# A change to a kernel

A Trainium2 kernel in raw Bass. Each change is traced through the code before it is run; then its result is given, and at the end why.

## The inputs

From the reference program:

~~~python
D_MODEL = 2048
BATCH = 1
SEQ = 256
DEPTH = 2
HEAD_DIM = 128
MLA_HEADS = 4
MLA_Q_LORA = 512
MLA_KV_LORA = 256
MLA_NOPE = 128
MLA_ROPE = 64
MLA_V = 128
FOX_HEADS = 4
NSA_HEADS = 8
NSA_KV_GROUPS = 2
NSA_GQA = NSA_HEADS // NSA_KV_GROUPS
NSA_CMP_LEN = 32
NSA_CMP_STRIDE = 16
NSA_CMP_HIDDEN = 512
NSA_SLC_BLOCK = 64
NSA_TOPK = 16
NSA_WINDOW = 512
NSA_SLC_Q_BLOCK = 64
W_MLA = MLA_HEADS * MLA_V
W_FOX = FOX_HEADS * HEAD_DIM
W_NSA = NSA_HEADS * HEAD_DIM
D_MIX = W_MLA + W_FOX + W_NSA
NSA_KV = NSA_KV_GROUPS * HEAD_DIM
IN_SPLITS = (MLA_Q_LORA, MLA_KV_LORA, MLA_ROPE,
             W_FOX, W_FOX, W_FOX, FOX_HEADS,
             W_NSA, NSA_KV, NSA_KV, NSA_KV, NSA_KV, NSA_KV, NSA_KV, 3 * NSA_HEADS)
IN_COLS = sum(IN_SPLITS)
Q_BLOCK = 128
ROPE_THETA = 500000.0
PARTIAL_ROT = HEAD_DIM // 4
D_FF = 4 * D_MODEL
MAX_POS_OFFSET = 1024
EPS = 1e-6
NEG = -1e30
BIG = 1e30
kernel_name = 'hybrid_mla_fox_nsa_block'
f32 = jnp.float32
~~~

The reference program's inputs, by name, type and shape:

~~~text
x: float32 [1, 256, 2048]
c: float32 [1, 2048]
positions: int32 [1, 256]
ada_w: float32 [2, 2048, 12288]
ada_b: float32 [2, 12288]
norm_mix: float32 [2, 2048]
norm_mlp: float32 [2, 2048]
w_in: float32 [2, 2048, 4956]
fox_b_f: float32 [2, 4]
mla_q_norm: float32 [2, 512]
mla_w_uq: float32 [2, 512, 768]
mla_kv_norm: float32 [2, 256]
mla_w_ukv: float32 [2, 256, 1024]
nsa_pos_k: float32 [2, 32, 128]
nsa_pos_v: float32 [2, 32, 128]
nsa_cmp_k_w1: float32 [2, 4096, 512]
nsa_cmp_k_w2: float32 [2, 512, 128]
nsa_cmp_v_w1: float32 [2, 4096, 512]
nsa_cmp_v_w2: float32 [2, 512, 128]
out_norm: float32 [2, 2048]
w_out: float32 [2, 2048, 2048]
mlp_w1: float32 [2, 2048, 8192]
mlp_w2: float32 [2, 8192, 2048]
final_norm: float32 [2048]
~~~

## The kernel

This version passes the check below. Parts that the changes do not touch are left out, as marked.

~~~python
import numpy as np
from contextlib import ExitStack
import concourse.bass as bass
from concourse import mybir
F32 = mybir.dt.float32
F32R = mybir.dt.float32r
I32 = mybir.dt.int32
ALU = mybir.AluOpType
ACT = mybir.ActivationFunctionType
AX = mybir.AxisListType
P = 128
D = 2048
SEQ = 256
LAYERS = 2
KT = D // P
FF = 4 * D
EPS = 1e-6
NEG = -1e30
MLA_SCALE = (128 + 64) ** -0.5
HEAD_SCALE = 128 ** -0.5
THETA = 500000.0
TWO_PI = 2 * np.pi
CHUNKS = {
# ... lines 24 to 31 left out
ORDER = []
# ... lines 33 to 42 left out
FRONT = len(ORDER)
assert FRONT == 158 and ORDER.count("cw1") == 32, FRONT
OUT_KT = [0, 2, 8, 10, 12, 14, 4, 6]
OUT_SPLIT = {0: "omla0", 2: "omla1", 4: "ofox0", 6: "ofox1", 8: "onsa0", 10: "onsa1", 12: "onsa2", 14: "onsa3"}
SUPERS = 4
MLP_LEN = SUPERS * 64
LAYER = FRONT + MLP_LEN
RING, RAW = 4, 7
ALL = LAYERS * LAYER
def mlp_order():
    out = []
    for b in range(4):
        for ch in range(3):
            out += [(0, ch)] * 2
    out += [(0, ch) for ch in range(3, 8) for p in range(8)]
    return out + [(s, ch) for s in range(1, SUPERS) for ch in range(8) for p in range(8)]
PIECES = []
# ... lines 60 to 65 left out
def acc_of(chunk):
    return CHUNKS[chunk][3] if type(chunk) is str else (8 * chunk[0] + chunk[1] + 1) % 3
LAST_PIECE, ACC_USE = {}, {}
# ... lines 69 to 74 left out
UNITS = [("mla", h) for h in range(4)] + [("slc", 7), ("win", 7)] + \
        [("slc", 0), ("slc", 1), ("slc", 2), ("win", 0), ("win", 1), ("win", 2)] + \
        [("slc", h) for h in range(3, 7)] + [("win", h) for h in range(3, 7)] + [("fox", h) for h in range(4)]
NU = len(UNITS)
UNIT_NO = {u: i for i, u in enumerate(UNITS)}
SLOTS = [0, 1, 2, 3, 4, 5, None, None] + list(range(6, 20)) + [None, None] + list(range(20, 24)) + [None, None]
SLOT_AT = [62, 65, 68, 71, 74, 77, 80, 83] + [95, 97, 99, 101, 103, 105, 109, 110, 112, 113, 114, 115, 117, 118] + \
          [120, 121] + [128, 129, 131, 133, 135, 137]
assert len(SLOTS) == len(SLOT_AT)
NQ_T = {0: "nqa0", 1: "nqa0", 2: "nqa1", 3: "nqb0", 4: "nqb0", 5: "nqb1", 6: "nqb1", 7: "nq7"}
PE_PRE, PE_POST, SIDE = {}, {}, {}
T_NO, T_BANK = {}, {}
ADA_BLOCKS = []
def side(Q, step, prio):
    SIDE.setdefault(Q, []).append((prio, len(SIDE[Q]), step))
def t_step(l, at, name, side_at, bank=0, prio=2, pre=False):
    (PE_PRE if pre else PE_POST).setdefault(at, []).append(("T", l, name))
    T_BANK[l, name] = bank
    side(side_at, ("T", l, name), prio)
def spread(n, first, last, skip=()):
    at = [q for q in range(first, last + 1) if q not in skip]
    return [at[(i * len(at)) // n] for i in range(n)]
def ada_block(l, kind, b, at):
    block = len(ADA_BLOCKS)
    ADA_BLOCKS.append((l, kind, b))
    for i, q in enumerate(at):
        if q is not None:
            side(q, ("ada", 16 * block + i), 5)
    return block
# ... lines 104 to 122 left out
for l in range(LAYERS):
    F = l * LAYER
    M = F + FRONT
# ... lines 126 to 169 left out
    def block_at(la, kind, b, first, last, name):
        at = spread(16, first, last, cw1_at)
        ada_block(la, kind, b, at)
        if name:
            if name in ("adaM1", "adaM2"):
                steps.append((at[-1] - F, name))
            else:
                steps.append((at[-1] - F, name + "a"))
                steps.append((at[-1] - F + (3 if kind == "M" or b == 0 else 1), name + "b"))
# ... lines 179 to 220 left out
    for (s, j), at in u_t.items():
# ... lines 222 to 236 left out
        at = spread(16, M + first, M + last, range(M - 3, M + 3))
# ... lines 238 to 259 left out
BORDERS = [FRONT, LAYER, LAYER + FRONT, ALL]
HALF_NO = {(0, "wo3"): 1, (0, (SUPERS - 1, 7)): 2, (1, "wo3"): 3, (1, (SUPERS - 1, 7)): 4}
PACKS = 2
T_COUNT = [PACKS, 0]
# ... lines 264 to 270 left out
SPLIT_KINDS = ("n1_", "n2_", "cq0", "cq1", "ckv0", "kcT", "vcT", "ofox", "omla", "onsa", "u0_", "u1_", "u2_", "u3_")
SPLIT_NO, X_NO, RESIDUALS = {}, {}, 0
# ... lines 273 to 288 left out
DVE_ORDER = [("ada", n) for n in range(16)] + DVE_ORDER
assert [n for k, n in DVE_ORDER if k == "ada"] == list(range(16 * len(ADA_BLOCKS))), "tiles out of order"
TILES = 16 * len(ADA_BLOCKS)
FIRST_RING = 8
FIRST_TILES = 64
BLOCK_NO = {b: i for i, b in enumerate(ADA_BLOCKS)}
def ada_of(l, name):
    if name[:4] == "next":
        return BLOCK_NO[1, name[4], int(name[5])]
    if name[:3] == "ada":
        return BLOCK_NO[l, name[3], int(name[4])]
    return BLOCK_NO[l, "H", int(name[3]) // 2]
COLUMNS_NO = {}
# ... lines 302 to 304 left out
ADA_LAST = {}
# ... lines 306 to 311 left out
DVE_AT = {e: i for i, e in enumerate(DVE_ORDER)}
LOADS = []
IN_RING = [e for e in DVE_ORDER if e[0] == "lo" or e[1] >= FIRST_TILES]
RING_NO = {e: i for i, e in enumerate(IN_RING)}
# ... lines 316 to 325 left out
Y_SLOT, Y_NO, Y_BEFORE = {}, {}, {}
# ... lines 327 to 340 left out
Y_LAST_T = {"cq": "cq1", "ckv": "kr", "kc": "kcT", "vc": "ks", "uq0": "uq0r", "uq1": "uq1r", "vs": "kw", "kv0": "k0",
            "kv1": "k1", "nqa": "nqa1", "nqb": "nqb1", "fq": "fq1", "fk": "fk1"}
Y_LAST_SPLIT = {"cq": "cq1", "ckv": "ckv0"}
# ... lines 344 to 348 left out
RMS = [(0, "n1", None)]
# ... lines 350 to 352 left out
GAINS = 54
G_MIX, G_MLP, G_OUT, G_Q, G_KV = 0, 16, 32, 48, 52
def trunk(nc, x, c, positions, inv_freq, ada_w, ada_b, norm_mix, norm_mlp, w_in, fox_b_f, mla_q_norm, mla_w_uq,
          mla_kv_norm, mla_w_ukv, nsa_pos_k, nsa_pos_v, cmp_k_w1, cmp_k_w2, cmp_v_w1, cmp_v_w2,
          out_norm, w_out, mlp_w1, mlp_w2, final_norm, out):
    with ExitStack() as ctx:
        def sb(name, shape, dt=F32):
            return ctx.enter_context(nc.sbuf_tensor(name, shape, dt))
        def sem(name):
            return ctx.enter_context(nc.semaphore(name))
        X = sb("X", [P, 2, D])
# ... lines 364 to 367 left out
        ada_acc = sb("ada_acc", [P, 1024])
        ybuf = sb("ybuf", [P, 2, 2, 512])
        arena = sb("arena", [P, 12544])
        ident, ones, causal = sb("ident", [P, P]), sb("ones", [P, P]), sb("causal", [P, P])
        gcols = sb("gcols", [P, LAYERS * GAINS + KT])
        bcols = sb("bcols", [P, LAYERS, 96])
        posT = sb("posT", [P, LAYERS, 2, 32])
        ada_A, ada_M = sb("ada_A", [P, 2, 16]), sb("ada_M", [P, 2, 16])
        scale_A, scale_M, gate_cols = sb("scale_A", [P, KT]), sb("scale_M", [P, KT]), sb("gate_cols", [P, KT])
        silu_c = sb("silu_c", [P, KT])
        cos, sin = sb("cos", [P, 2, 32]), sb("sin", [P, 2, 32])
        rope_a, rope_b = sb("rope_a", [P, P]), sb("rope_b", [P, P])
        halves = sb("halves", [8, 2])
        fbias = sb("fbias", [P, LAYERS, 4])
        cmask = sb("cmask", [P, 2, 16])
        any_ok = sb("any_ok", [P, 2])
        Rsel = sb("Rsel", [32, P])
        I2 = sb("I2", [64, 32])
        bmask = sb("bmask", [P, 8])
        small = sb("small", [P, 176])
        ss, ms, rstd, mhalf = small[:, 0:2], small[:, 2:4], small[:, 4:6], small[:, 6:8]
        pos_f = small[:, 8:10]
# ... lines 390 to 395 left out
        gates = small[:, 64:112].rearrange("p (m h r) -> p m h r", m=2, h=8)
        cmx, csum = small[:, 112:128], small[:, 128:144]
        ss4 = small[:, 144:152].rearrange("p (m j) -> p m j", m=2)
        asum = small[:, 164:172]
        lf8 = small[:, 112:128].rearrange("p (m r) -> p m r", m=2)
        SS = {name: small[:, 152 + 2 * i:154 + 2 * i] for i, name in enumerate(("cq", "ckv", "omla", "onsa", "ofox"))}
        def area(at, n):
            return arena[:, at:at + n]
        MQ, O_MLA = area(0, 1024).rearrange("p (h t) -> p h t", h=4), area(0, 1024).rearrange("p (h m n) -> p h m n", h=4, m=2)
        MQR, MKR = area(1024, 512).rearrange("p (a t) -> p a t", a=2), area(1536, 256)
        junk_mla = area(1024, 512).rearrange("p (h n) -> p h n", h=4)
        cs, cpt = area(1024, 256), area(1280, 256).rearrange("p (m q) -> p m q", m=2)
        tri, cum, vcmp = area(1024, 128), arena[0:8, 1536:1792], arena[0:32, 1792:1920]
        MK = area(1792, 1024).rearrange("p (h t) -> p h t", h=4)
        hpre, hid = arena[0:64, 1792:2304], area(2304, 128).rearrange("p (j r) -> p j r", j=4)
        hx, ht, kcmp = area(2432, 128), area(2560, 128), area(2688, 32)
        FK = area(1792, 1024).rearrange("p (h t) -> p h t", h=4)
        MV = area(2816, 1024).rearrange("p (m n) -> p m n", m=2)
        VBD = area(2816, 1024).rearrange("p (h n) -> p h n", h=8)
        FV = area(2816, 1024).rearrange("p (m n) -> p m n", m=2)
        GTM = area(1792, 2048)
        KS, KW = (area(3840 + 512 * i, 512).rearrange("p (g t) -> p g t", g=2) for i in range(2))
        VS, VW = (area(4864 + 512 * i, 512).rearrange("p (m n) -> p m n", m=2) for i in range(2))
        junk_o = [area(3840, 1024), area(4864, 1024)]
        decay_k = [arena[0:8, 4352 + 1024 * (hh // 2) + 256 * (hh % 2):4608 + 1024 * (hh // 2) + 256 * (hh % 2)]
                   for hh in range(4)]
        NQ = area(5888, 2048).rearrange("p (h t) -> p h t", h=8)
        GTA, FNB = area(5888, 2048), area(5888, 2048)
        blk = area(7936, 1024).rearrange("p (l r) -> p l r", l=32)
        ONSA = area(7936, 2048).rearrange("p (h m n) -> p h m n", h=8, m=2)
        ONSA_T = area(7936, 2048).rearrange("p (h t) -> p h t", h=8)
        Pb, PTb = (area(9984 + 768 * i, 768).rearrange("p (u n) -> p u n", u=2) for i in range(2))
        junk = [area(9984, 512), area(10496, 512)]
        cw2 = [area(11520 + 512 * j, 512).rearrange("p (j n) -> p j n", j=4) for j in range(2)]
        FQ, O_FOX = area(11520, 1024).rearrange("p (h t) -> p h t", h=4), area(11520, 1024).rearrange("p (h m n) -> p h m n", h=4, m=2)
        first_raw = area(0, FIRST_RING * 1024).rearrange("p (r n) -> p r n", r=FIRST_RING)
        uflat = [uT_hi[:, :, :].rearrange("p k t -> p (k t)"), uT_lo[:, :, :].rearrange("p k t -> p (k t)")]
        BLK = [u[:, 1536:1536 + 33 * 64] for u in uflat]
        rows = ybuf[:, :, :, :].rearrange("p b m n -> p (b m) n")[:, :, 0:P]
        c_rows = ybuf[0:KT, 0, 0, P:2 * P]
        pair = ctx.enter_context(nc.psum_tensor("pair", [P, 2, 512], F32))
        acc = [ctx.enter_context(nc.psum_tensor(f"acc{i}", [P, 2, 512], F32)) for i in range(2)] + [pair]
        bank_S = pair[:, 0, :].rearrange("p (a t) -> p a t", a=4)
        bank_PT = pair[:, 1, :].rearrange("p (a t) -> p a t", a=4)
        bank_T = ctx.enter_context(nc.psum_tensor("bank_T", [P, 2, SEQ], F32))
        bank_O = ctx.enter_context(nc.psum_tensor("bank_O", [P, 2, SEQ], F32))
        BANKS = [bank_T, bank_O]
        FLAT = [b[:, :, :].rearrange("p a t -> p (a t)") for b in BANKS]
# ... lines 444 to 449 left out
        t_full, t_free = [sem("t_full"), sem("o_full")], [sem("t_free"), sem("o_free")]
# ... lines 451 to 456 left out
        fz, fe, fl, fmin, decay_done = sem("fz"), sem("fe"), sem("fl"), sem("fmin"), sem("decay_done")
# ... lines 458 to 470 left out
        def t_no(l, name):
            return T_NO[l, name]
        def t_is_free(l, name):
            return t_free[T_BANK[l, name]], T_NO[l, name] + 1
        def t_is_full(l, name):
            return t_full[T_BANK[l, name]], T_NO[l, name] + 1
        def chunk_done(l, chunk):
            return LAST_PIECE[l, chunk] + 1
        def acc_out(l, chunk):
            return acc_free[acc_of(chunk)], ACC_USE[l, chunk] + 1
        def split_value(l, name):
            return SPLIT_NO[l, name] + 1
        def y_value(l, name):
            return y_full[Y_SLOT[l, name]], Y_NO[l, name] + 1
        def y_slot(l, name):
            return ybuf[:, Y_SLOT[l, name]]
        def y_half(l, name, t):
            return ybuf[:, Y_SLOT[l, name], :, 256 * t:256 * t + 256]
        def rms_no(l, name, m=None):
            return RMS.index((l, name, m))
        def sums_no(l, name):
            return 10 * l + 2 * ("cq", "ckv", "omla", "onsa", "ofox").index(name) + 2
        def quarter(l, name):
            m = "ab".index(name[3])
            return ybuf[:, Y_SLOT[l, f"{name[:2]}y0{name[3]}"], m, :].rearrange("p (k t) -> p k t", k=4)
        def gains(l, at, n):
            return gcols[:, l * GAINS + at:l * GAINS + at + n]
        def unit(l, u):
            return l * NU + u + 1
        def free_y(eng, l, name):
            before = Y_BEFORE[l, name]
            if before is not None and before[0] == l and before[1] in Y_LAST_T:
                eng.wait_ge(*t_is_full(l, Y_LAST_T[before[1]]))
                if before[1] in Y_LAST_SPLIT:
                    eng.wait_ge(split_done, split_value(l, Y_LAST_SPLIT[before[1]]))
# ... lines 506 to 508 left out
            def slot_free(what, n):
                i = RING_NO[what, n]
                if i >= RAW:
                    before, k = IN_RING[i - RAW]
                    sp.wait_ge(lo_done if before == "lo" else ada_used, k + 1)
                return i % RAW
# ... lines 515 to 564 left out
            def link(ins):
                nonlocal n
                n += 1
                ins.then_inc(pool_own, 1)
                pool.wait_ge(pool_own, n)
            def select(out_, fill, base, pattern, mult, op=ALU.is_ge):
                link(gp.affine_select(out=out_, in_=out_, compare_op=op, fill=fill, base=base, pattern=pattern,
                                      channel_multiplier=mult))
# ... lines 573 to 610 left out
        def _(act):
# ... lines 612 to 614 left out
            act.dma_start(X[:, :, :], x_dram).then_inc(x_landed, 16)
            act.wait_ge(t_free[0], 1)
            a.activation(silu_c[:], gcols[:, LAYERS * GAINS:], ACT.Exp, scale=-1.0).then_inc(silu_e, 1)
            for l in range(LAYERS):
# ... lines 619 to 626 left out
            def hi(Q, n):
                i = RING_NO["lo", Q]
                act.wait_ge(raw_landed[i % RAW], 16 * (i // RAW + 1))
                if Q >= RING:
                    act.wait_ge(piece_used, Q - RING + 1)
                a.activation(w_hi[:, Q % RING, :, 0:n], w_raw[:, i % RAW, :, 0:n], ACT.Copy).then_inc(hi_done, 1)
            def x_squares(k, j, halves=(0, 1)):
                if k:
                    act.wait_ge(x_squared, 8 * k + 2 * j + halves[0])
                for m in halves:
                    a.activation(junk[m], X[:, m, 512 * j:512 * j + 512], ACT.Square, accum_out=ss4[:, m, j:j + 1]
                                 ).then_inc(x_squared, 1)
            def squares(l, name, srcs, junks):
                for m in range(2):
                    if junks[0] is junks[1] and m:
                        act.wait_ge(sumsq, sums_no(l, name) - 1)
                    a.activation(junks[m], srcs[m], ACT.Square, accum_out=SS[name][:, m:m + 1]).then_inc(sumsq, 1)
            def split_hi(l, name, v, dst, scales, shifts=None):
                bank, free = T_BANK[l, name], t_free[T_BANK[l, name]]
                act.wait_ge(*t_is_full(l, name))
                for k in range(2):
                    if shifts is None:
                        ins = a.activation(v[:, k, :], BANKS[bank][:, k, :], ACT.Copy, scale=scales[:, k:k + 1])
                    else:
                        ins = a.activation(v[:, k, :], BANKS[bank][:, k, :], ACT.Identity, scale=scales[:, k:k + 1],
                                           bias=shifts[:, k:k + 1])
                ins.then_inc(free, 1)
                act.wait_ge(*t_is_free(l, name))
                a.activation(dst, v, ACT.Copy).then_inc(v_hi, 1)
            def split_hi_quarter(l, name):
# ... lines 657 to 663 left out
                for half in range(2):
# ... lines 665 to 674 left out
                    a.activation(hT_hi[:, 2 * half:2 * half + 2, P * m:P * m + P], v[:, 2 * half:2 * half + 2, :], ACT.Copy
                                 ).then_inc(v_hi, 1)
            def turn_out(l, name, dst, n, scale=1.0):
                act.wait_ge(*t_is_full(l, name))
                a.activation(dst, FLAT[0][:, 0:n], ACT.Copy, scale=scale).then_inc(t_free[0], 1)
            def flat(ap):
                return ap.rearrange("p a t -> p (a t)")
            def t_out(l, name):
# ... lines 683 to 688 left out
                elif name in ("fk0", "fk1"):
                    j = int(name[-1])
                    turn_out(l, name, flat(FK[:, 2 * j:2 * j + 2, :]), 512)
                elif name in ("uq0n", "uq1n"):
                    j = int(name[2])
                    turn_out(l, name, flat(MQ[:, 2 * j:2 * j + 2, :]), 512, MLA_SCALE)
                elif name in ("uq0r", "uq1r"):
                    turn_out(l, name, MQR[:, int(name[2]), :], SEQ, MLA_SCALE)
                elif name in ("k0", "k1"):
                    j = int(name[-1])
                    turn_out(l, name, flat(MK[:, 2 * j:2 * j + 2, :]), 512)
                elif name == "kr":
                    turn_out(l, name, MKR, SEQ)
                elif name == "ks":
                    turn_out(l, name, flat(KS), 512)
                elif name == "kw":
                    turn_out(l, name, flat(KW), 512)
                elif name in ("cq0", "cq1"):
                    j = int(name[-1])
                    split_hi(l, name, y_half(l, "cq", j), uT_hi[:, 2 * j:2 * j + 2, :], gains(l, G_Q + 2 * j, 2))
                elif name == "ckv0":
                    split_hi(l, name, y_half(l, "ckv", 0), uT_hi[:, 4:6, :], gains(l, G_KV, 2))
                elif name in ("kcT", "vcT"):
                    j = ("kcT", "vcT").index(name)
# ... lines 713 to 747 left out
                elif name[0] == "u" and name[2] == "_":
                    s, t = int(name[1]), int(name[3:])
                    v = y_half(l, (s, t // 2), t % 2)
                    act.wait_ge(*t_is_full(l, name))
                    a.activation(v, BANKS[T_BANK[l, name]][:, :, :], ACT.Square).then_inc(t_free[T_BANK[l, name]], 1)
                    act.wait_ge(*t_is_free(l, name))
                    a.activation(uT_hi[:, 2 * t:2 * t + 2, :], v, ACT.Copy).then_inc(v_hi, 1)
            def relu(l, s, j):
                act.wait_ge(piece_used, chunk_done(l, (s, j)))
                if j == 0 and s:
                    act.wait_ge(x_done, X_NO[l, (s - 1, 7)])
                if j >= 2:
                    act.wait_ge(split_done, split_value(l, f"u{s}_{2 * j - 3}"))
                a.activation(y_slot(l, (s, j)), acc[acc_of((s, j))][:, :, :], ACT.Relu
                             ).then_inc(y_full[Y_SLOT[l, (s, j)]], 1)
                act.wait_ge(*y_value(l, (s, j)))
                act.sem_inc(acc_free[acc_of((s, j))], 1)
            def slot(l, s):
                b = SLOTS[s - 1] if s >= 1 else None
                if b is not None:
                    act.wait_ge(s_pt, unit(l, b))
                    a.activation(PTb[:, b % 2, :], bank_PT[:, 0:3, :].rearrange("p a t -> p (a t)"), ACT.Copy
                                 ).then_inc(s_ptev, 1)
            def exps(l, s):
                u = SLOTS[s]
                if u is not None:
                    act.wait_ge(s_max, unit(l, u))
                    a.activation(Pb[:, u % 2, 0:128], bank_S[:, 0, :], ACT.Exp, bias=nmax[:, u % 4, 0:1],
                                 accum_out=psums[:, u % 4, 0:1])
                    a.activation(Pb[:, u % 2, 128:384], bank_S[:, 1:3, :].rearrange("p a t -> p (a t)"), ACT.Exp,
                                 bias=nmax[:, u % 4, 1:2], accum_out=psums[:, u % 4, 1:2]).then_inc(s_exp, 1)
# ... lines 779 to 840 left out
            def hidden(l, j):
                act.wait_ge(piece_used, cw1_done(l, j))
                if j:
                    act.wait_ge(*t_is_full(l, "hid0"))
                    a.activation(hpre, acc[1][0:64, 1, :], ACT.Copy).then_inc(acc_free[1], 1)
                else:
                    a.activation(hpre, acc[1][0:64, 0, :], ACT.Copy).then_inc(hpre_done, 1)
            def cw1_done(l, j):
                at = [Q for Q in range(l * LAYER, l * LAYER + FRONT) if PIECES[Q][1] == "cw1"]
                return at[16 * j + 15] + 1
            def bias_rows(l):
                act.wait_ge(s_pv, unit(l, UNIT_NO["fox", 3]))
                act.dma_start(GTM, ada_b[l:l + 1, 5 * D:6 * D].broadcast_to([P, D])).then_inc(bias_landed, 16)
            def fill_first(j):
                free_y(act, 0, f"n1y{j}")
                act.wait_ge(rstd_done, rms_no(0, "n1") + 1)
                y = y_slot(0, f"n1y{j}")
                for m in range(2):
                    ins = a.activation(y[:, m, :], X[:, m, 512 * j:512 * j + 512], ACT.Copy, scale=rstd[:, m:m + 1])
                ins.then_inc(y_full[Y_SLOT[0, f"n1y{j}"]], 1)
            def result(m):
                act.wait_ge(rstd_done, rms_no(LAYERS, "n1", m) + 1)
                act.wait_ge(gain_done, 2)
                for j in range(2):
                    xs = X[:, m, 512 * j:512 * j + 512]
                    a.activation(xs, xs, ACT.Copy, scale=rstd[:, m:m + 1]).then_inc(out_act, 1)
# ... lines 867 to 915 left out
            act.dma_start(rope_b[:, 0:2].bitcast(I32), positions.rearrange("a (m p) -> p (a m)", p=P),
                          allow_slow_non_contiguous=True).then_inc(loaded, 16)
            act.dma_start(rope_b[:, 32:64], inv_freq.broadcast_to([P, 32])).then_inc(loaded, 16)
            act.dma_start(fbias[:, :, :].rearrange("p l h -> p (l h)"),
# ... lines 920 to 934 left out
        def _(dve):
# ... lines 936 to 938 left out
            def link(ins):
                nonlocal own
                own += 1
                ins.then_inc(dve_own, 1)
                dve.wait_ge(dve_own, own)
            def bc(ap, axis, n):
                ap = ap.unsqueeze(axis)
                shape = list(ap.shape)
                shape[axis] = n
                return ap.broadcast_to(shape)
            dve.wait_ge(t_full[0], 1)
            v.tensor_copy(gcols[:, LAYERS * GAINS:], FLAT[0][:, 0:KT]).then_inc(t_free[0], 1)
            dve.wait_ge(silu_e, 1)
            link(v.tensor_scalar_add(silu_c[:], silu_c[:], 1.0))
            link(v.reciprocal(silu_c[:], silu_c[:]))
            link(v.tensor_tensor(silu_c[:], silu_c[:], gcols[:, LAYERS * GAINS:], ALU.mult))
            def columns():
                dve.wait_ge(t_full[0], 2)
                n = LAYERS * GAINS
                v.tensor_copy(gcols[:, 0:n], FLAT[0][:, 0:n])
                v.tensor_copy(bcols[:, :, :].rearrange("p l c -> p (l c)"), FLAT[0][:, n:n + 192])
                v.tensor_copy(posT[:].rearrange("p l k s -> p (l k s)"), FLAT[0][:, n + 192:n + 192 + P]
                              ).then_inc(t_free[0], 1)
            def angles():
                dve.wait_ge(loaded, 48)
# ... lines 964 to 970 left out
                MAGIC = 1.5 * 2 ** 23
# ... lines 972 to 1008 left out
            def ada_columns(l, name):
                la, kind, b = ADA_BLOCKS[ada_of(l, name)]
                sums = FLAT[0][:, 0:8]
                if name[-1] in "ab":
                    half = "ab".index(name[-1])
                    dve.wait_ge(*t_is_full(l, name))
                    v.tensor_reduce(asum[:, 4 * half:4 * half + 4], FLAT[0].rearrange("p (k t) -> p k t", k=4), AX.X,
                                    ALU.add).then_inc(t_free[0], 1)
                    if half == 0:
                        return
# ... lines 1019 to 1028 left out
                else:
                    dve.wait_ge(*t_is_full(l, name))
                    v.tensor_tensor(*add).then_inc(t_free[0], 1)
                    dve.wait_ge(*t_is_free(l, name))
                v.scalar_tensor_tensor(mul[:, 4 * b:4 * b + 4], cols[:, 1, 4 * b:4 * b + 4], 1.0,
                                       gains(la, at + 4 * b, 4), ALU.add, ALU.mult).then_inc(columns_done, 1)
            def mean_square(l, name, width, sums):
                v.tensor_scalar(ms, sums, 1.0 / width, EPS, ALU.mult, ALU.add).then_inc(meansq, 1)
                dve.wait_ge(rstd_done, rms_no(l, name) + 1)
            def norm(l, name, m=None):
                k = 2 * l + (name == "n2")
                dve.wait_ge(x_squared, 8 * k + (7 if m == 0 else 8))
                cols = slice(0, 2) if m is None else slice(m, m + 1)
                link(v.tensor_reduce(ss[:, cols], ss4[:, cols, :], AX.X, ALU.add))
                v.tensor_scalar(ms[:, cols], ss[:, cols], 1.0 / D, EPS, ALU.mult, ALU.add).then_inc(meansq, 1)
                if k:
                    dve.wait_ge(rstd_done, rms_no(l, name, m) + 1)
            def gain(j):
                dve.wait_ge(x_squared, 16 * LAYERS + 2 * j + 2)
                if j == 0:
                    dve.wait_ge(fn_landed, 16)
                xs = X[:, :, 512 * j:512 * j + 512]
                v.tensor_tensor(xs, xs, bc(FNB[:, 512 * j:512 * j + 512], 1, 2), ALU.mult).then_inc(gain_done, 1)
            def result(m):
                dve.wait_ge(gain_done, 3)
                xs = X[:, m, 1024:1536]
                v.tensor_scalar(xs, xs, rstd[:, m:m + 1], None, ALU.mult).then_inc(out_dve, 1)
                xs = X[:, m, 1536:2048]
                v.scalar_tensor_tensor(xs, xs, rstd[:, m:m + 1], FNB[:, 1536:2048], ALU.mult, ALU.mult
                                       ).then_inc(out_dve, 1)
            def fill(l, which, j, half=None):
                name = f"{which}y{j}" + ("" if half is None else "ab"[half])
                free_y(dve, l, name)
                y = y_slot(l, name)
                for m in range(2) if half is None else (half,):
                    ins = v.tensor_scalar(y[:, m, :], X[:, m, 512 * j:512 * j + 512], rstd[:, m:m + 1], None, ALU.mult)
                ins.then_inc(y_full[Y_SLOT[l, name]], 1)
            def lo(Q, n):
                dve.wait_ge(hi_done, Q + 1)
                v.tensor_tensor(w_lo[:, Q % RING, :, 0:n], w_raw[:, RING_NO["lo", Q] % RAW, :, 0:n],
                                w_hi[:, Q % RING, :, 0:n].bitcast(F32), ALU.subtract).then_inc(lo_done, 1)
            def rope(x1, x2, cs_, sn_, ta, tb):
                v.tensor_tensor(ta, x1, sn_, ALU.mult)
                v.tensor_tensor(tb, x2, sn_, ALU.mult)
                v.tensor_tensor(x1, x1, cs_, ALU.mult)
                link(v.tensor_tensor(x2, x2, cs_, ALU.mult))
                v.tensor_tensor(x1, x1, tb, ALU.subtract)
                return v.tensor_tensor(x2, x2, ta, ALU.add)
            def rope_heads(y, col, heads):
                hv = y[:, :, col:col + 128 * heads].rearrange("p m (h d) -> p m h d", h=heads)
                n = 2 * heads * 16
                ta = rope_a[:, 0:n].rearrange("p (m h f) -> p m h f", m=2, h=heads)
                tb = rope_b[:, 0:n].rearrange("p (m h f) -> p m h f", m=2, h=heads)
                cs_, sn_ = bc(cos[:, :, 0:32:2], 2, heads), bc(sin[:, :, 0:32:2], 2, heads)
                return rope(hv[:, :, :, 0:16], hv[:, :, :, 16:32], cs_, sn_, ta, tb)
            def scaled(l, name, width):
                y = y_slot(l, name)
                dve.wait_ge(sumsq, sums_no(l, name))
                mean_square(l, name, width, SS[name])
                for m in range(2):
                    last = v.tensor_scalar(y[:, m, 0:width], y[:, m, 0:width], rstd[:, m:m + 1], None, ALU.mult)
                return last
            def evac(l, name):
# ... lines 1092 to 1097 left out
                if name in ("cq", "ckv", "kc", "vc", "nqb"):
                    dve.wait_ge(*acc_out(l, name))
                    if name == "cq":
                        scaled(l, name, 512).then_inc(full, 1)
                    elif name == "ckv":
                        if l == 0:
                            dve.wait_ge(trig_done, 1)
                        ta = rope_a[:, 0:64].rearrange("p (m f) -> p m f", m=2)
                        tb = rope_b[:, 0:64].rearrange("p (m f) -> p m f", m=2)
                        link(rope(y[:, :, 256:288], y[:, :, 288:320], cos[:], sin[:], ta, tb))
                        v.tensor_copy(y[:, :, 320:384], y[:, :, 256:320])
                        scaled(l, name, 256).then_inc(full, 1)
                    elif name == "kc":
                        rope_heads(y, 0, 3).then_inc(full, 1)
                    elif name == "vc":
                        rope_heads(y, 256, 2).then_inc(full, 1)
                    else:
                        rope_heads(y, 0, 4).then_inc(full, 1)
                    return
                if name == "vs":
# ... lines 1118 to 1131 left out
                if name == "nqa":
                    v.tensor_copy(y[:, :, 0:384], a_[:, :, 4:388])
                    v.tensor_tensor(lfa, a_[:, :, 0:4], bc(fbias[:, l, :], 1, 2), ALU.add).then_inc(done, 1)
                    dve.wait_ge(*acc_out(l, name))
                    v.tensor_scalar(lf, lfa, -1.0, None, ALU.mult)
# ... lines 1137 to 1144 left out
            def residual(l, chunk, j, m=None):
# ... lines 1146 to 1166 left out
                else:
                    ins.then_inc(free, 1)
                    dve.wait_ge(*acc_out(l, chunk))
                v.tensor_tensor(xs, xs, tmp, ALU.add).then_inc(x_done, 1)
            def split(l, name, v_, dst_lo, hi_src):
                dve.wait_ge(v_hi, split_value(l, name))
                v.tensor_tensor(dst_lo, v_, hi_src.bitcast(F32), ALU.subtract).then_inc(split_done, 1)
            def t_out(l, name):
# ... lines 1175 to 1179 left out
                elif name in ("kcT", "vcT"):
# ... lines 1181 to 1186 left out
                    for half in range(2):
                        src = bank_T[:, :, 16 * half:16 * half + 240].rearrange("p g (n s) -> p s g n", s=16)
                        pe_ = posT[:, l, j, 16 * half:16 * half + 16]
                        for gi in range(2):
                            ins = v.tensor_tensor(b4[:, 16 * half:16 * half + 16, gi, 0:15], src[:, :, gi, :],
                                                  bc(pe_, 2, 15), ALU.add)
                    ins.then_inc(t_free[0], 1)
                    dve.wait_ge(v_hi, split_value(l, name))
                    B = BLK[j][:, 0:2048].rearrange("p (s r) -> p s r", s=32)
# ... lines 1196 to 1212 left out
                    ada_columns(l, name)
                elif name[:3] == "gtm":
                    j = int(name[3])
                    gate = GTM[:, 512 * j:512 * j + 512]
                    dve.wait_ge(*t_is_full(l, name))
                    dve.wait_ge(bias_landed, 16 * l + 16)
                    v.tensor_tensor(gate, gate, FLAT[T_BANK[l, name]], ALU.add).then_inc(t_free[T_BANK[l, name]], 1)
                elif name == "cum":
                    dve.wait_ge(*t_is_full(l, name))
                    v.tensor_copy(cum, bank_T[0:8, 0, :]).then_inc(t_free[0], 1)
                elif name in ("hid0", "hid1"):
                    j = int(name[-1])
                    dve.wait_ge(*t_is_full(l, name))
                    v.tensor_copy(hx, FLAT[0][:, 0:128]).then_inc(t_free[0], 1)
                    dve.wait_ge(*t_is_free(l, name))
                    link(v.tensor_tensor(ht, hx, hx, ALU.mult))
                    link(v.tensor_scalar(ht, ht, 0.044715, 1.0, ALU.mult, ALU.add))
                    v.tensor_tensor(ht, ht, hx, ALU.mult).then_inc(gelu_in, 1)
                    dve.wait_ge(gelu_t, l * 2 + j + 1)
                    link(v.tensor_scalar(ht, ht, 1.0, 0.5, ALU.add, ALU.mult))
                    v.tensor_tensor(hid.rearrange("p j r -> p (j r)"), ht, hx, ALU.mult).then_inc(hid_done, 1)
                elif name == "kcmp":
                    dve.wait_ge(*t_is_full(l, name))
                    v.tensor_copy(kcmp, FLAT[0][:, 0:32]).then_inc(t_free[0], 1)
                elif name == "vcmp":
                    dve.wait_ge(*t_is_full(l, name))
                    v.tensor_copy(vcmp, FLAT[0][0:32, 0:128]).then_inc(t_free[0], 1)
                elif name == "vrep":
                    dve.wait_ge(*t_is_full(l, name))
                    v.tensor_tensor(VBD, bc(FLAT[0][:, 0:128], 1, 8), bc(bmask[:], 2, 128), ALU.mult
                                    ).then_inc(t_free[0], 1)
                elif name == "csc":
                    dve.wait_ge(*t_is_full(l, name))
                    c4 = cs.rearrange("p (m h n) -> p m h n", m=2, h=8)
                    c3 = cs.rearrange("p (r n) -> p r n", n=16)
                    v.tensor_tensor(c4, FLAT[0][:, 0:256].rearrange("p (m h n) -> p m h n", m=2, h=8),
                                    bc(cmask[:], 2, 8), ALU.add).then_inc(t_free[0], 1)
                    dve.wait_ge(*t_is_free(l, name))
                    link(v.tensor_reduce(cmx, c3, AX.X, ALU.max))
# ... lines 1252 to 1259 left out
                elif name[:2] == "co":
# ... lines 1261 to 1264 left out
                    o = ONSA[:, 4 * half:4 * half + 4, m, :]
                    v.tensor_tensor(o, o, FLAT[0].rearrange("p (h n) -> p h n", h=4), ALU.add).then_inc(t_free[0], 1)
                elif name[0] == "u" and name[2] == "_":
                    s, t = int(name[1]), int(name[3:])
# ... lines 1269 to 1271 left out
            def diagonals(l, j):
                if j == 0:
                    dve.wait_ge(*t_is_full(l, "fq1"))
                if j >= 2:
                    dve.wait_ge(*t_is_full(l, f"gta{j - 2}"))
                for k in range(4):
                    ins = v.tensor_scalar(ybuf[:, 1, j % 2, 128 * k:128 * k + 128], ident[:],
                                          gate_cols[:, 4 * j + k:4 * j + k + 1], None, ALU.mult)
                ins.then_inc(diag_done, 1)
            def decay(l):
                for h in range(4):
                    v.tensor_scalar(decay_k[h], cum, ident[0:8, 4 + h:5 + h], ident[0:8, h:h + 1], ALU.mult, ALU.add)
                v.tensor_scalar(cum, cum, halves[:, 0:1], halves[:, 1:2], ALU.mult, ALU.add).then_inc(decay_done, 1)
            def norm_o(l, name):
                o, width = {"ofox": (O_FOX, 512), "omla": (O_MLA, 512), "onsa": (ONSA, 1024)}[name]
                dve.wait_ge(sumsq, sums_no(l, name))
                mean_square(l, name, width, SS[name])
                for m in range(2):
                    ins = v.tensor_scalar(o[:, :, m, :], o[:, :, m, :], rstd[:, m:m + 1], None, ALU.mult)
                ins.then_inc(o_ready, 1)
            def slot(l, s):
                nonlocal heads_out
# ... lines 1294 to 1310 left out
                if u is not None:
# ... lines 1312 to 1314 left out
                    v.tensor_reduce(nmax[:, u % 4, 1:2], bank_S[:, 1:3, :].rearrange("p a t -> p (a t)"), AX.X,
                                    ALU.max, negate=True).then_inc(s_max, 1)
            def after(Q):
                for step in SIDE.get(Q, []):
# ... lines 1319 to 1368 left out
        def _(pe):
            pe.wait_ge(consts, 1)
            pe.wait_ge(c_landed, 16)
            pe.transpose(FLAT[0][:, 0:KT], c_rows, ident[0:KT, 0:KT]).then_inc(t_full[0], 1)
            pe.wait_ge(packed, 16 * 8 * LAYERS)
            pe.wait_ge(t_free[0], 1)
            o = 0
            for n, count in enumerate((LAYERS * GAINS, 96, 96, P)):
# ... lines 1377 to 1380 left out
            def t_begin(l, name):
                bank, n = T_BANK[l, name], T_NO[l, name]
                if n:
                    pe.wait_ge(t_free[bank], n)
                return BANKS[bank], FLAT[bank], t_full[bank]
            def turn(l, name, blocks, ready):
                bank, flat_, full = t_begin(l, name)
                pe.wait_ge(*ready)
                for k, halves in enumerate(blocks):
                    for m in range(2):
                        mm = pe.transpose(bank[:, k, P * m:P * m + P], halves[m], ident[:])
                mm.then_inc(full, 1)
            def from_y(l, name, cols):
                y = y_slot(l, name)
                return [[y[:, m, c0:c0 + P] for m in range(2)] for c0 in cols]
            Y_SOURCE = {"nqa0": ("nqa", (0, 128)), "nqa1": ("nqa", (256,)), "fq0": ("fq", (0, 128)),
                        "fq1": ("fq", (256, 384)), "fk0": ("fk", (0, 128)), "fk1": ("fk", (256, 384)),
                        "cq0": ("cq", (0, 128)), "cq1": ("cq", (256, 384)), "ckv0": ("ckv", (0, 128)),
                        "kr": ("ckv", (256,)), "nqb0": ("nqb", (0, 128)), "nqb1": ("nqb", (256, 384)),
                        "uq0n": ("uq0", (0, 128)), "uq0r": ("uq0", (256,)), "nq7": ("kc", (0,)),
                        "kcT": ("kc", (128, 256)), "uq1n": ("uq1", (0, 128)), "uq1r": ("uq1", (256,)),
                        "vcT": ("vc", (0, 128)), "ks": ("vc", (256, 384)), "k0": ("kv0", (0, 128)),
                        "kw": ("vs", (0, 128)), "k1": ("kv1", (0, 128))}
            def t_in(l, name):
                if name[:3] in ("n1_", "n2_") and name[3] in "ab":
                    bank, flat_, full = t_begin(l, name)
                    yn, m = f"{name[:2]}y0{name[3]}", "ab".index(name[3])
                    pe.wait_ge(*y_value(l, yn))
                    for k in range(4):
                        mm = pe.transpose(flat_[:, P * k:P * k + P], y_slot(l, yn)[:, m, P * k:P * k + P], ident[:])
                    mm.then_inc(full, 1)
                elif name[:3] in ("n1_", "n2_"):
# ... lines 1413 to 1478 left out
            def compressed_scores(l, part):
                bank, flat_, full = t_begin(l, "csc") if part == 0 else (bank_T, FLAT[0], t_full[0])
                if part == 0:
                    pe.wait_ge(t_free[0], t_no(l, "nqb1") + 1)
                for h in ((0, 1, 2), (3, 4, 5), (6, 7))[part]:
                    for m in range(2):
                        o = 128 * m + 16 * h
                        mm = pe.matmul(flat_[:, o:o + 16], NQ[:, h, P * m:P * m + P],
                                       kcmp[:, 16 * (h // 4):16 * (h // 4) + 16], start=True, stop=True)
                if part == 2:
                    mm.then_inc(full, 1)
            def product(Q, halves=(0, 1)):
                l, chunk, p = PIECES[Q]
                a_ = acc[acc_of(chunk)]
# ... lines 1493 to 1495 left out
                if type(chunk) is not str:
                    s, ch = chunk
                    if ch == 0 and s == 0:
                        pe.wait_ge(split_done, split_value(l, f"n2_{p}" if p > 1 else f"n2_{'ab'[halves[0]]}" + "2" * p))
                    if ch >= 4:
                        st_hi, st_lo = uT_hi, uT_lo
                        if ch == 4:
                            pe.wait_ge(split_done, split_value(l, f"u{s}_{p}"))
                else:
                    w, c0, n, x_ = CHUNKS[chunk]
                    if chunk == "cq":
                        pe.wait_ge(split_done, split_value(l, f"n1_{p}" if p > 1 or l == 0 else f"n1_{'ab'[halves[0]]}" + "2" * p))
                    elif w == "uq":
                        st_hi, st_lo, last = uT_hi, uT_lo, p == 1
# ... lines 1510 to 1544 left out
            def scores(l, u):
# ... lines 1546 to 1550 left out
                parts = {"mla": (f"uq{h // 2}r", f"k{h // 2}"), "fox": (f"fq{h // 2}", f"fk{h // 2}", "cum"),
                         "slc": (NQ_T[h], "ks"), "win": (NQ_T[h], "kw")}[kind]
                pe.wait_ge(t_free[0], max(t_no(l, t) for t in parts) + 1)
                if kind == "fox":
                    pe.wait_ge(decay_done, l + 1)
                for m in range(2):
                    qt = slice(P * m, P * m + P)
                    keys = P * (m + 1)
                    o = bank_S[:, 0, :] if m == 0 else bank_S[:, 1:3, :].rearrange("p a t -> p (a t)")
                    if kind == "fox":
                        pe.matmul(o, FQ[:, h, qt], FK[:, h, 0:keys], start=True, stop=False)
                        mm = pe.matmul(o, cum[:, qt], decay_k[h][:, 0:keys], start=False, stop=True)
                    elif kind == "mla":
                        r = 64 * (h % 2)
                        pe.matmul(o, MQ[:, h, qt], MK[:, h, 0:keys], start=True, stop=False)
                        mm = pe.matmul(o, MQR[r:r + 64, h // 2, qt], MKR[r:r + 64, 0:keys], start=False, stop=True)
                    else:
                        k_ = KS if kind == "slc" else KW
                        mm = pe.matmul(o, NQ[:, h, qt], k_[:, h // 4, 0:keys], start=True, stop=True)
                mm.then_inc(s_scores, 1)
            def probs_t(l, u):
                pe.wait_ge(s_exp, unit(l, u))
                if u:
                    pe.wait_ge(s_ptev, unit(l, u - 1))
                for k in range(3):
                    mm = pe.transpose(bank_PT[:, k, :], Pb[:, u % 2, P * k:P * k + P], ident[:])
                mm.then_inc(s_pt, 1)
            def values(l, u):
                kind, h = UNITS[u]
                pe.wait_ge(s_ptev, unit(l, u))
                if u:
                    pe.wait_ge(s_oev, unit(l, u - 1))
                pe.wait_ge(*acc_out(l, {"slc": "vs", "win": "vw", "fox": "fv", "mla": f"kv{h // 2}"}[kind]))
                V, c0 = {"fox": (FV, P * h), "mla": (MV, P * h), "slc": (VS, P * (h // 4)), "win": (VW, P * (h // 4))}[kind]
                v0, v1 = V[:, 0, c0:c0 + P], V[:, 1, c0:c0 + P]
                pt = PTb[:, u % 2, :]
                pe.matmul(bank_O[:, 0, 0:P], pt[:, 0:P], v0, start=True, stop=True)
                pe.matmul(bank_O[:, 1, 0:P], pt[:, P:2 * P], v0, start=True, stop=False)
                pe.matmul(bank_O[:, 1, 0:P], pt[:, 2 * P:3 * P], v1, start=False, stop=True).then_inc(s_pv, 1)
            def slot(l, s):
                if s >= 2 and SLOTS[s - 2] is not None:
                    values(l, SLOTS[s - 2])
                if SLOTS[s] is not None:
                    scores(l, SLOTS[s])
                if s >= 1 and SLOTS[s - 1] is not None:
                    probs_t(l, SLOTS[s - 1])
            def then(Q):
                for kind, l, what in PE_POST.get(Q, []):
                    if kind == "csc":
                        compressed_scores(l, what)
                    elif kind == "T" and what != "csc":
                        t_in(l, what)
                    elif kind == "slot":
                        slot(l, what)
# ... lines 1605 to 1624 left out
_INS = ["x", "c", "positions", "inv_freq", "ada_w", "ada_b", "norm_mix", "norm_mlp", "w_in", "fox_b_f", "mla_q_norm",
        "mla_w_uq", "mla_kv_norm", "mla_w_ukv", "nsa_pos_k", "nsa_pos_v", "nsa_cmp_k_w1", "nsa_cmp_k_w2",
        "nsa_cmp_v_w1", "nsa_cmp_v_w2", "out_norm", "w_out", "mlp_w1", "mlp_w2", "final_norm"]
def kernel(**inputs):
# ... lines 1629 to 1633 left out
    for name in _INS:
        a = freq if name == "inv_freq" else np.ascontiguousarray(inputs[name])
        arrays[f"in_{name}"] = a
        args.append(nc.dram_tensor(f"in_{name}", a.shape, mybir.dt.from_np(a.dtype), kind="ExternalInput").ap())
    args.append(nc.dram_tensor("result", (1, SEQ, D), F32, kind="ExternalOutput").ap())
# ... lines 1639 to 1642 left out
~~~

## The check

Each version is built for the chip and then run in the instruction-level simulator with its race detector on. The run must end, and the outputs must be finite and agree with the reference within bounds. A version can fail by a data race, a semaphore race, a deadlock, NaN or inf, wrong values, a read of memory that it has not written, or a refusal by the build. The simulator fills memory that was never written with NaN and refuses most reads of bytes that still belong to an earlier tile. The race detector takes semaphore waits and drains, with what follows from them, as order. Queue order serves between TensorE's matmuls and transposes, except in the row-tile case below; on another engine it does not order a compute instruction's write after an earlier compute instruction's read, whatever the distance. It also counts as data races, when nothing orders them, two engines on one PSUM bank and 32-partition quadrant, reads included; two matmuls from different row tiles of one tiling mode into one bank and quadrant; and two Pool instructions in which different Q7 cores both read or both write the same 16 partitions, the cores being counted from each operand's start partition. A wait on an engine's compute instruction covers its earlier compute instructions. Most reads of SBUF or PSUM bytes last written under another tensor's name are refused, padding included.

## Change 1, to the kernel above

~~~diff
--- before.py
+++ after.py
@@ -402,10 +402,10 @@
         def area(at, n):
             return arena[:, at:at + n]
         MQ, O_MLA = area(0, 1024).rearrange("p (h t) -> p h t", h=4), area(0, 1024).rearrange("p (h m n) -> p h m n", h=4, m=2)
-        MQR, MKR = area(1024, 512).rearrange("p (a t) -> p a t", a=2), area(1536, 256)
+        MQR, MKR = (area(at, 512).rearrange("p (a t) -> p a t", a=2) for at in (1024, 5888))
         junk_mla = area(1024, 512).rearrange("p (h n) -> p h n", h=4)
         cs, cpt = area(1024, 256), area(1280, 256).rearrange("p (m q) -> p m q", m=2)
-        tri, cum, vcmp = area(1024, 128), arena[0:8, 1536:1792], arena[0:32, 1792:1920]
+        tri, cum, vcmp = area(1024, 128), area(1536, 256), arena[0:32, 1792:1920]
         MK = area(1792, 1024).rearrange("p (h t) -> p h t", h=4)
         hpre, hid = arena[0:64, 1792:2304], area(2304, 128).rearrange("p (j r) -> p j r", j=4)
         hx, ht, kcmp = area(2432, 128), area(2560, 128), area(2688, 32)
@@ -417,8 +417,7 @@
         KS, KW = (area(3840 + 512 * i, 512).rearrange("p (g t) -> p g t", g=2) for i in range(2))
         VS, VW = (area(4864 + 512 * i, 512).rearrange("p (m n) -> p m n", m=2) for i in range(2))
         junk_o = [area(3840, 1024), area(4864, 1024)]
-        decay_k = [arena[0:8, 4352 + 1024 * (hh // 2) + 256 * (hh % 2):4608 + 1024 * (hh // 2) + 256 * (hh % 2)]
-                   for hh in range(4)]
+        decay_k = [area(4352 + 1024 * (hh // 2) + 256 * (hh % 2), 256) for hh in range(4)]
         NQ = area(5888, 2048).rearrange("p (h t) -> p h t", h=8)
         GTA, FNB = area(5888, 2048), area(5888, 2048)
         blk = area(7936, 1024).rearrange("p (l r) -> p l r", l=32)
@@ -698,7 +697,7 @@
                     j = int(name[-1])
                     turn_out(l, name, flat(MK[:, 2 * j:2 * j + 2, :]), 512)
                 elif name == "kr":
-                    turn_out(l, name, MKR, SEQ)
+                    turn_out(l, name, flat(MKR), 512)
                 elif name == "ks":
                     turn_out(l, name, flat(KS), 512)
                 elif name == "kw":
@@ -1105,7 +1104,8 @@
                         ta = rope_a[:, 0:64].rearrange("p (m f) -> p m f", m=2)
                         tb = rope_b[:, 0:64].rearrange("p (m f) -> p m f", m=2)
                         link(rope(y[:, :, 256:288], y[:, :, 288:320], cos[:], sin[:], ta, tb))
-                        v.tensor_copy(y[:, :, 320:384], y[:, :, 256:320])
+                        v.memset(y[:, :, 320:384], 0.0)
+                        v.tensor_copy(y[:, :, 384:448], y[:, :, 256:320])
                         scaled(l, name, 256).then_inc(full, 1)
                     elif name == "kc":
                         rope_heads(y, 0, 3).then_inc(full, 1)
@@ -1219,7 +1219,8 @@
                     v.tensor_tensor(gate, gate, FLAT[T_BANK[l, name]], ALU.add).then_inc(t_free[T_BANK[l, name]], 1)
                 elif name == "cum":
                     dve.wait_ge(*t_is_full(l, name))
-                    v.tensor_copy(cum, bank_T[0:8, 0, :]).then_inc(t_free[0], 1)
+                    link(v.memset(cum, 0.0))
+                    v.tensor_copy(cum[0:8, :], bank_T[0:8, 0, :]).then_inc(t_free[0], 1)
                 elif name in ("hid0", "hid1"):
                     j = int(name[-1])
                     dve.wait_ge(*t_is_full(l, name))
@@ -1280,8 +1281,8 @@
                 ins.then_inc(diag_done, 1)
             def decay(l):
                 for h in range(4):
-                    v.tensor_scalar(decay_k[h], cum, ident[0:8, 4 + h:5 + h], ident[0:8, h:h + 1], ALU.mult, ALU.add)
-                v.tensor_scalar(cum, cum, halves[:, 0:1], halves[:, 1:2], ALU.mult, ALU.add).then_inc(decay_done, 1)
+                    v.tensor_scalar(decay_k[h], cum, ident[:, 4 + h:5 + h], ident[:, h:h + 1], ALU.mult, ALU.add)
+                v.tensor_scalar(cum[0:8, :], cum[0:8, :], halves[:, 0:1], halves[:, 1:2], ALU.mult, ALU.add).then_inc(decay_done, 1)
             def norm_o(l, name):
                 o, width = {"ofox": (O_FOX, 512), "omla": (O_MLA, 512), "onsa": (ONSA, 1024)}[name]
                 dve.wait_ge(sumsq, sums_no(l, name))
@@ -1396,7 +1397,7 @@
             Y_SOURCE = {"nqa0": ("nqa", (0, 128)), "nqa1": ("nqa", (256,)), "fq0": ("fq", (0, 128)),
                         "fq1": ("fq", (256, 384)), "fk0": ("fk", (0, 128)), "fk1": ("fk", (256, 384)),
                         "cq0": ("cq", (0, 128)), "cq1": ("cq", (256, 384)), "ckv0": ("ckv", (0, 128)),
-                        "kr": ("ckv", (256,)), "nqb0": ("nqb", (0, 128)), "nqb1": ("nqb", (256, 384)),
+                        "kr": ("ckv", (256, 320)), "nqb0": ("nqb", (0, 128)), "nqb1": ("nqb", (256, 384)),
                         "uq0n": ("uq0", (0, 128)), "uq0r": ("uq0", (256,)), "nq7": ("kc", (0,)),
                         "kcT": ("kc", (128, 256)), "uq1n": ("uq1", (0, 128)), "uq1r": ("uq1", (256,)),
                         "vcT": ("vc", (0, 128)), "ks": ("vc", (256, 384)), "k0": ("kv0", (0, 128)),
@@ -1561,9 +1562,8 @@
                         pe.matmul(o, FQ[:, h, qt], FK[:, h, 0:keys], start=True, stop=False)
                         mm = pe.matmul(o, cum[:, qt], decay_k[h][:, 0:keys], start=False, stop=True)
                     elif kind == "mla":
-                        r = 64 * (h % 2)
                         pe.matmul(o, MQ[:, h, qt], MK[:, h, 0:keys], start=True, stop=False)
-                        mm = pe.matmul(o, MQR[r:r + 64, h // 2, qt], MKR[r:r + 64, 0:keys], start=False, stop=True)
+                        mm = pe.matmul(o, MQR[:, h // 2, qt], MKR[:, h % 2, 0:keys], start=False, stop=True)
                     else:
                         k_ = KS if kind == "slc" else KW
                         mm = pe.matmul(o, NQ[:, h, qt], k_[:, h // 4, 0:keys], start=True, stop=True)
~~~

### Trace

1. The hunks in order.
   - MKR moves from arena 1536:1792 to 5888:6400 and becomes [P,2,256]; MQR stays at 1024:1536.
   - `cum` grows from 8 to 128 partitions of 1536:1792.
   - `decay_k` grows to 128 partitions in the same columns (4352, 4608, 5376, 5632, 256 each).
   - "kr" evacuation copies 512 columns of FLAT[0].
   - The ckv evacuation zeroes y columns 320:384 and puts the rope key copy at 384:448.
   - "cum" gains a linked memset and copies only `cum[0:8, :]`.
   - `decay` runs on 128 partitions, and its final scaling on rows 0:8.
   - The "kr" transposes take columns (256, 320).
   - MLA scores use all 128 partitions of MQR and `MKR[:, h % 2, 0:keys]`.

2. Shapes of the arena views. The generator gives two [P,2,256] views, for 1024 and 5888, and unpacks to MQR, MKR. The arena has 12544 columns, so 6400 is in bounds, and no tensor grows. `flat(MKR)` is [P,512] against `FLAT[0][:, 0:512]`, and `flat` is defined above `t_out`. The shapes agree.

3. ckv values. After `link(rope(...))` columns 256:320 hold the rotated key. `v.memset(y[:, :, 320:384], 0.0)` zeroes 64 columns for both m, and the copy fills 384:448 from 256:320. The y slot is 512 wide, so this fits. Does the copy read unfinished rope output? The final rope add is linked, but the x1 subtract before it is not; the link waits on the later add, and a wait on an engine's compute instruction covers its earlier compute instructions. `scaled(l, name, 256)` then touches only 0:256, so neither zeros nor copies are scaled, and its last instruction carries y_full after both new writes.

4. Could the wider use of the slot hit a tenant before or after? After: `Y_LAST_T` maps "ckv" to "kr", and "kr" reads 256:448 before its t_full, which `free_y` waits for. The ckv0 split writes `y_half(l, "ckv", 0)`, columns 0:256, disjoint from the transposes. Before: the guard at the head of `evac` is left out; `free_y` as printed frees a slot rather than columns. That the guard covers 384:448 is probable, not shown.

5. kr transpose. The generic tail of `t_in` is left out; `turn` with `from_y` gives block k=0 = columns 256:384 and k=1 = 320:448. Transposed, block 0 has the key on partitions 0-63 and zeros on 64-127; block 1 is the reverse. Four 128x128 transposes fill all 512 columns of bank_T, so `turn_out` reads nothing unwritten. Evacuation waits for t_full and signals t_free[0] as before.

6. MLA scores. For h=0, MQR[:, 0] has head 0 on 0-63 and head 1 on 64-127; MKR[:, 0] multiplies head 1 by zero. For h=1, MKR[:, 1] keeps only partitions 64-127. h=2 and 3 repeat this with MQR[:, 1]. MQR is written on all partitions by "uq0r"/"uq1r" (columns 256:384), so no NaN meets a zero. The sums equal the old 64-row products. Both operands start at partition 0 and match in contraction 128. The printed wait is for t_free[0] up to "uqXr" and "kX"; "kr" is covered if its T number is smaller, which its earlier chunk indicates.

7. Who else owns 5888:6400? The views are NQ heads 0 and 1, GTA, FNB, and first_raw slots 5 (5120:6144) and 6 (6144:7168). First_raw: the first 64 tiles are four blocks of 16, and `ada_A` with `4 * b` shows four A blocks; cq's eight pieces need all n1 columns scaled by them. DVE has then consumed tiles 61 and 62 before ckv's y_full, from which kr's t_full follows. Loading lines are left out, but the ring is bounded to those tiles.

8. NQ heads 0 and 1 are the sharp question: does "nqa0" overwrite MKR before mla head 3 reads it? Units mla 0-3 sit in slots 0-3, at Q=62, 65, 68, 71. Slots 4 and 5 (74, 77) are slc and win of head 7, fed by "nq7" from the kc chunk at NQ columns 7680:7936, outside MKR. Heads 0-2 start only at slot 8, Q=95. The T positions are left out, but this layout fits nqa arriving after the MLA units. Given that, ACT's write of NQ[0:2] waits for nqa0's t_full, raised by a PE transpose behind the mla-3 matmuls. The Trainium skill's TensorE page says matmuls start and complete in program order, so that wait covers the reads.

9. Across layers. GTA of layer 0 is finished by the residuals that produce X for the MLP and layer 1's n1; kr of layer 1 depends on that X. Conversely GTA's write in a layer already had to follow the last NQ reads, later than MKR's reads. FNB is loaded for the final gain; its load is left out, but it shares all these columns with the later-read NQ and GTA.

10. cum. `dve.wait_ge(*t_is_full(l, name))` precedes the memset, so layer 0's fox matmuls, earlier on PE, are complete. Who holds rows 8-127 of 1536:1792? The printed neighbours end at 1536 (cpt, MQR, junk_mla) or begin at 1792 (MK, vcmp, GTM), and MKR has left. The old first_raw contents are dead by step 7. `link` orders the memset before the copy to rows 0:8, so the overlapping writes are ordered.

11. decay. Scalars `ident[:, 4 + h:5 + h]` and `ident[:, h:h + 1]` are [P,1], one dtype, which meets the VectorE rule for two pointer scalars. For rows 8-127 both are 0 (h at most 3, so at most column 7), giving 0*0+0 = 0; rows 0-7 are unchanged. `halves` has 8 partitions, matching `cum[0:8, :]`. Is the in-place write of cum newly exposed to the decay reads? It writes only rows 0:8, the same reads and write as in the passing version; rows 8-127 gain reads but no later write. The copy-to-decay read is the old pair, and the memset is already waited for.

12. decay_k on 128 rows covers exactly KW (4352:4864) and VW (5376:5888). Win matmuls read those columns on all partitions including 0-7, so the order that protected rows 0-7 protects every row. The fourth block ends at 5888, just short of MKR/NQ. Fox then multiplies zero rows with zero rows. The call site in `after` is left out, its position unaltered.

13. Semaphore totals: the new link raises dve_own and its local count together; t_free, y_full, decay_done and s_scores keep one increment each. No wait was removed.

14. Weighing: values, shapes and orders agree on the printed lines. The riskiest new access is MKR in NQ's first heads, closed by nqa0's t_full wait provided its transpose follows slot 3, which the head-7 units suggest. The remaining risk lies in the unseen schedule. The forecast is that the version passes.

Verdict before the run: it passes the check (chance of passing: 86 in 100).

### Result

The version failed with a data race.

~~~text
RaceCondition: Single-core race (core 0)
WRITE(arena) without proper synchronization with prior op READ(arena) which is DVE instruction #561, but this WRITE is only synchronized with DVE instructions through #552.
Prior Instruction I-7634 : DVE TensorScalarPtr out=[dt.float32@arena_set+5632:[[12544, 128], [1, 256]]] in=[dt.float32@arena_set+1536:[[12544, 128], [1, 256]], dt.float32@ident_set+7:[[128, 128], [1, 1]], dt.float32@ident_set+3:[[128, 128], [1, 1]]] op0=AluOpType.mult reverse0=False op1=AluOpType.add reverse1=False apply_transpose=False is_tensor_scalar_addr=False is_scalar_tensor_tensor=False is_tensor_tensor_scan=False negate_second_output=False 
Current Instruction I-7635 : DVE TensorScalarPtr out=[dt.float32@arena_set+1536:[[12544, 8], [1, 256]]] in=[dt.float32@arena_set+1536:[[12544, 8], [1, 256]], dt.float32@halves_set:[[2, 8], [1, 1]], dt.float32@halves_set+1:[[2, 8], [1, 1]]] op0=AluOpType.mult reverse0=False op1=AluOpType.add reverse1=False apply_transpose=False is_tensor_scalar_addr=False is_scalar_tensor_tensor=False is_tensor_tensor_scan=False negate_second_output=False  update:S[decay_done]++1
~~~

## Why change 1 failed

Another version passed the same check. Against the failing version:

~~~diff
--- before.py
+++ after.py
@@ -377,7 +377,7 @@
         silu_c = sb("silu_c", [P, KT])
         cos, sin = sb("cos", [P, 2, 32]), sb("sin", [P, 2, 32])
         rope_a, rope_b = sb("rope_a", [P, P]), sb("rope_b", [P, P])
-        halves = sb("halves", [8, 2])
+        halves = sb("halves", [P, 2])
         fbias = sb("fbias", [P, LAYERS, 4])
         cmask = sb("cmask", [P, 2, 16])
         any_ok = sb("any_ok", [P, 2])
@@ -1282,7 +1282,7 @@
             def decay(l):
                 for h in range(4):
                     v.tensor_scalar(decay_k[h], cum, ident[:, 4 + h:5 + h], ident[:, h:h + 1], ALU.mult, ALU.add)
-                v.tensor_scalar(cum[0:8, :], cum[0:8, :], halves[:, 0:1], halves[:, 1:2], ALU.mult, ALU.add).then_inc(decay_done, 1)
+                v.tensor_scalar(cum, cum, halves[:, 0:1], halves[:, 1:2], ALU.mult, ALU.add).then_inc(decay_done, 1)
             def norm_o(l, name):
                 o, width = {"ofox": (O_FOX, 512), "omla": (O_MLA, 512), "onsa": (ONSA, 1024)}[name]
                 dve.wait_ge(sumsq, sums_no(l, name))
~~~

In `decay`, the fourth loop trip (h=3: `ident` offsets 7 and 3, output at 5632) reads all of `cum`, 128 partitions of columns 1536:1792. The next instruction, I-7635, writes `cum[0:8, :]` in those columns. No wait or `link` stands between them: the write is ordered only through DVE #552, and the read is #561. The task's rule decides it: off TensorE, queue order does not order a write after an earlier read.

The passing kernel had the same unlinked pair. There `cum` had 8 rows, so the final instruction read and wrote in place exactly the region that the loop had read. Likely the detector lets that instruction's own identical read stand in for the earlier reads. An 8-row read does not stand in for a 128-row one. No printed rule states this.

The repair's second hunk makes the final instruction cover all of `cum`. The first widens `halves` so that its scalars have 128 rows. Neither adds a wait, so the report is silenced rather than an order added.

On a chip, likely only the checker objects. The Trainium skill's VectorE and TensorE pages make the queue strict FIFO and the engine a streaming one, and rows 0-7 have the same read and write as before. Not run.

The trace in hindsight. Step 11 reached the right pair and closed it wrongly: "It writes only rows 0:8, the same reads and write as in the passing version". The reads were not the same. `cum` had become `area(1536, 256)`, so each loop read spans 128 partitions while the write spans 8. The step let the passing code stand for an order, although no wait is printed between the loop and the last line and the stated rule denies queue order there. Setting the two access patterns side by side, `cum` against `cum[0:8, :]`, would have shown that the exact match of the passing kernel was gone.

The same step's "rows 8-127 gain reads but no later write" is also false: layer 1's `link(v.memset(cum, 0.0))` writes them. That pair is ordered, since PE waits for `decay_done` before the fox scores and the memset waits for the later t_full. Step 13's "No wait was removed" is true but does not show that none was needed. Step 14's "values, shapes and orders agree on the printed lines" is false for the order in `decay`, and "The remaining risk lies in the unseen schedule" is false too, since both instructions of the race are printed.

To carry over. When a change widens a buffer but narrows an in-place update of it to a slice, compare the update's access pattern with the earlier unlinked reads on that engine, and look for a wait on those reads. A pass with identical patterns does not carry over to a partial overlap.
